# A change to a kernel

A Trainium2 kernel in raw Bass. Each change is traced through the code before it is run; then its result is given, and at the end why.

## The inputs

From the reference program:

~~~python
D_MODEL = 1024
BATCH = 1
SEQ = 256
DEPTH = 2
HEAD_DIM = 64
ROT_DIM = HEAD_DIM // 4
ROPE_THETA = 500000.0
DIL_GROUPS = ((128, 1), (512, 4), (2048, 16))
HEADS_PER_DIL_GROUP = 2
N_HEADS_A = len(DIL_GROUPS) * HEADS_PER_DIL_GROUP
N_HEADS_B = 6
N_HEADS_M = 4
MOBA_BLOCK = 256
MOBA_TOPK = 3
MOBA_Q_CHUNK = 32
N_MEM = 256
D_FF = 4 * D_MODEL
N_BRANCH = 3
WIDTH_A = N_HEADS_A * HEAD_DIM
WIDTH_A_OUT = HEADS_PER_DIL_GROUP * HEAD_DIM
WIDTH_B = N_HEADS_B * HEAD_DIM
WIDTH_M = N_HEADS_M * HEAD_DIM
D_IN = 3 * WIDTH_A + 3 * WIDTH_B + WIDTH_M + N_BRANCH * D_MODEL
RMS_EPS = 1e-6
NEG_INF = -1e30
DEPTH_2 = 1
GRID_W = 64
CTX_LEN = 256
MLA_HEADS = 8
QK_NOPE = 128
QK_ROPE = 64
V_DIM = 128
Q_LORA = 384
KV_LORA = 256
ROPE_BASE = 10000.0
ROPE_PAIRS = QK_ROPE // 4
Q_BLOCK = 128
ATTN_SCALE = (QK_NOPE + QK_ROPE) ** -0.5
MLA_WIDTH = MLA_HEADS * V_DIM
ML_HEADS = 4
ML_INNER = 1024
ML_HEAD_DIM = ML_INNER // ML_HEADS
QKV_BLOCK = 4
QKV_NBLK = ML_INNER // QKV_BLOCK
def setup_inputs(seed=0):
    out = dict(first_inputs(seed))
    for name, value in second_inputs(seed + 1).items():
        if name != "x":
            out[name + "_2"] = value
    return out
def setup_inputs(seed=0):
    import zlib
    import numpy as np
    out = dict(_drawn_inputs(seed))
    spreads = {}
    factors = {'norm_mix': 2.823,
     'norm_mem': 8.0,
     'ctx_2': 3.395,
     'b_mod_2': 3.679,
     'norm1_2': 8.0,
     'q_norm_2': 8.0,
     'w_uq_2': 3.277,
     'kv_norm_2': 8.0,
     'conv_b_2': 8.0,
     'w_gate_2': 2.681,
     'ml_norm_2': 47.966,
     'ml_skip_2': 8.0,
     'norm2_2': 8.0,
     'final_norm_2': 7.953}
    for name, (base, spread) in spreads.items():
        noise = np.random.default_rng([zlib.crc32(name.encode()), seed]).standard_normal(out[name].shape)
        drawn = base * np.exp(spread * noise) if base else spread * noise
        out[name] = jnp.asarray(drawn.astype(out[name].dtype))
    for name, factor in factors.items():
        out[name] = (out[name] * factor).astype(out[name].dtype)
    return out
~~~

## The kernel

This version passes the check below. Parts that the changes do not touch are left out, as marked.

~~~python
from contextlib import ExitStack
import numpy as np
import concourse.bass as bass
from concourse import mybir
ALU = mybir.AluOpType
ACT = mybir.ActivationFunctionType
F32 = mybir.dt.float32
F32R = mybir.dt.float32r
U32 = mybir.dt.uint32
AX_X = mybir.AxisListType.X
P = 128
D = 1024
# ... lines 13 to 29 left out
MH, MD = 4, 256
# ... lines 31 to 171 left out
def build(nc, w, out):
    at, _ = constants()
    start = {}
    with ExitStack() as ctx:
# ... lines 176 to 218 left out
        S = carve(16384, 3, 768)
# ... lines 220 to 237 left out
        psum = ctx.enter_context(nc.psum_tensor("psum", [P, 8, UN], F32))
# ... lines 239 to 338 left out
        v_most, v_last = carve(21504, 4 * MH - 1, MD + 1), carve(10816, MD + 1)
# ... lines 340 to 450 left out
        at_sb = sem("at_sb")
        raw_full = sem("raw_full")
        dec_v = sem("dec_v")
        dec_a = sem("dec_a")
        w_v = sem("w_v")
# ... lines 456 to 508 left out
            return ring[:, s, :, :] if s < R else more_slots[s - R]
        def columns_of(u, i):
            if ring_slot(u) == R + 15:
                a, _, part = parted[max(0, i - 1)]
                return part[:, UN * i - a:UN * i - a + UN]
            return slot(u).rearrange("p c n -> p (c n)")[:, UN * i:UN * i + UN]
        def landed(u):
            return slot_in[ring_slot(u)] if ring_slot(u) < R else more_in[ring_slot(u) - R]
        def slot_hi(u):
            return ring_hi[:, u % R1, :, :]
        def slot_lo(u):
            return ring_lo[:, u % R1, :, :]
        def unit_done(u):
            return R1 + u + 1
        def split_hi(act, l, u):
            act.wait_ge(slot_in[u % R1], l * (UNITS1 // R1) * 16 + 16 * (u // R1 + 1))
            act.wait_ge(slots_free, l * UNITS1 + unit_done(u - R1))
            c = SHORT.get(u, UC)
            act.activation(slot_hi(u)[:, 0:c, :], slot(u)[:, 0:c, :], ACT.Copy).then_inc(hi_sb, 1)
        def split2_hi(act, i):
            u, (c, n) = U_IN + i, SPLIT2[i]
            act.wait_ge(slot_in[u % R1], 16 * (u // R1 + 1))
            act.wait_ge(slots_free, unit_done(u - R1))
            act.activation(slot_hi(u)[:, 0:c, 0:n], slot(u)[:, 0:c, 0:n], ACT.Copy).then_inc(hi_sb, 1)
        def split2_lo(pool, i):
            u, (c, n) = U_IN + i, SPLIT2[i]
            pool.wait_ge(hi_sb, PIECES + DEPTH * len(SPLIT) + i + 1)
            pool.tensor_tensor(slot_lo(u)[:, 0:c, 0:n], slot(u)[:, 0:c, 0:n], slot_hi(u)[:, 0:c, 0:n].bitcast(F32), ALU.subtract)\
                .then_inc(lo_p, 1)
        def split_lo(eng, l, u):
            eng.wait_ge(hi_sb, PIECES + l * len(SPLIT) + SPLIT.index(u) + 1)
            done = lo_v if (l, u) in LO_VECTOR else lo_p
            c = SHORT.get(u, UC)
            eng.tensor_tensor(slot_lo(u)[:, 0:c, :], slot(u)[:, 0:c, :], slot_hi(u)[:, 0:c, :].bitcast(F32), ALU.subtract).then_inc(done, 1)
        block = ctx.enter_context(nc.Block())
        def chunks(a):
            return a.rearrange("(c p) n -> p c n", p=P)
        def layer_units(l):
            mkv, win, wpj = w["w_mem_kv"], w["w_in"], w["w_proj"]
            wo, up, dn = w["w_out"], w["w_up"], w["w_down"]
            first = [(0, 0), (1, 0), (0, 1), (1, 1)]
            def tiles(a, n0, n1):
                return [chunks(a[l, UN * kh:UN * kh + UN, UN * n:UN * n + UN]) for n in range(n0, n1) for kh in range(2)]
            def crossed(a):
                return [chunks(a[l, UN * kh:UN * kh + UN, UN * n:UN * n + UN]) for n, kh in first]
            src = crossed(win) + tiles(win, 2, 5)
            src += [chunks(mkv[l, UN * kh:UN * kh + UN, :]) for kh in range(2)]
            src += tiles(win, 5, 11)
            for n in range(2):
                src += [chunks(wpj[l, 0:512, UN * n:UN * n + UN]), chunks(wpj[l, 512:768, UN * n:UN * n + UN])]
            src += crossed(wo)
            src += crossed(up) + tiles(up, 2, 8)
            src += [chunks(dn[l, UN * kg:UN * kg + UN, UN * n:UN * n + UN]) for kg in range(8) for n in range(2)]
            assert len(src) == UNITS1
            return src
        def sync_block2(sp, load):
            win, wuq, wukv, wout = (w[n][0] for n in ("w_in_2", "w_uq_2", "w_ukv_2", "w_out_2"))
            def columns(a, c0, n):
                return [chunks(a[UN * kh:UN * kh + UN, c0:c0 + n]) for kh in range(2)]
            src = []
            for c0, n in IN_TILES:
                src += columns(win, c0, n)
            src += [chunks(wuq[:, 384 * n:384 * n + 384]) for n in range(4)]
            src += [chunks(wukv[:, UN * n:UN * n + UN]) for n in range(4)]
            src += [chunks(wout[UN * kh:UN * kh + UN, UN * n:UN * n + UN]) for kh in range(2) for n in range(2)]
            assert U_IN + len(src) == U_EX
            for i, s in enumerate(src):
                load(U_IN + i, s, unit_done(U_IN + i - R1))
            def expert_unit(i):
                half = i >= EX_WHOLE
                c, i = (i - EX_WHOLE) // EG, EX_WHOLE + (i - EX_WHOLE) % EG if half else i
                name, q, e = ("w_e_gate_2", "w_e_up_2", "w_e_down_2")[i % 48 // 16], i // 4 % 4, EG * (i // 48) + i % EG
                rows = w[name][0].rearrange("e (p q c) n -> e q p (c n)", p=P, q=4)[e, q]
                return rows[:, c * D:(c + 1) * D] if half else rows
            def first_free(s):
                if s == R + 14:
                    sp.wait_ge(vt_full, 4)
                elif s == R + 15:
                    sp.wait_ge(dec_v, 2 * MH)
                    sp.wait_ge(gb_full, 1)
                elif s == R + 3:
                    sp.wait_ge(sk_full, 2)
                elif s == R:
                    sp.wait_ge(raw_full, MH)
                elif s in (R + 1, R + 2):
                    sp.wait_ge(raw_full, 2 * MH)
                elif s == R + 4:
                    sp.wait_ge(num_full, MH - 1)
                elif s == R + 11:
                    sp.wait_ge(zg_sb, 6)
                elif s in (R + 5, R + 6, R + 7):
                    sp.wait_ge(num_full, MH)
                elif s in (R + 8, R + 9):
                    sp.wait_ge(turn_full, FULL + 6)
                elif s == R + 10:
                    sp.wait_ge(slots_free, unit_done(U_OUT + 1))
                elif s == R + 12:
                    sp.wait_ge(lg_full, 2)
                elif s == R + 13:
                    sp.wait_ge(norm_a, NORM_A + 7)
                elif s < R:
                    sp.wait_ge(slots_free, unit_done(U_OUT + s % R1))
            for i in EX_ORDER:
                u, src = U_EX + i, expert_unit(i)
                first_free(EX_FIRST[i])
                if EX_FIRST[i] == R + 15:
                    for a, b, part in parted:
                        sp.dma_start(part, src[:, a:b]).then_inc(landed(u), 16)
                else:
                    sp.dma_start(slot(u).rearrange("p c n -> p (c n)"), src).then_inc(landed(u), 16)
            def expert_pair(i):
                name, h, e = ("w_e_gate_2", "w_e_up_2", "w_e_down_2")[i % 48 // 16], i // 8 % 2, EG * (i // 48) + i % EG
                return w[name][0].rearrange("e (p h m) n -> e h p (m n)", p=P, h=2)[e, h]
            def pair_place(u):
                s = ring_slot(u)
                if s < R:
                    return ring[:, s:s + 2, :, :].rearrange("p r c n -> p (r c n)")
                return arena[:, MORE_AT[s - R]:MORE_AT[s - R] + 2 * UC * UN]
            sp.wait_ge(o2_half, 3)
            for half in range(2):
                for load, held in EX_LATE[:2]:
                    if half:
                        sp.wait_ge(slots_free, unit_done(U_EX + held))
                    for i in load:
                        u, cs = U_EX + i, slice(half * D, half * D + D)
                        sp.dma_start(slot(u).rearrange("p c n -> p (c n)")[:, cs], expert_unit(i)[:, cs]).then_inc(landed(U_EX + load[0]), 16)
            for load, held in EX_LATE[2:]:
                u = U_EX + load[0]
                sp.wait_ge(slots_free, unit_done(U_EX + held))
                if len(load) == 2:
                    sp.dma_start(pair_place(u), expert_pair(load[0])).then_inc(landed(u), 16)
                else:
                    src = expert_unit(load[0])
                    sp.dma_start(slot(u).rearrange("p c n -> p (c n)")[:, 0:src.shape[1]], src).then_inc(landed(u), 16)
            for t in range(TT):
                sp.wait_ge(fin_v, t + 1)
                if t == 1:
                    sp.wait_ge(norm_a, NORM_A + 14)
                sp.dma_start(out.rearrange("b (t p) d -> p (b t) d", p=P)[:, t, :], xn[:, t, :]).then_inc(out_done, 16)
            sp.wait_ge(out_done, 16 * TT)
        def tensor_block2(pe, unit_ready, product, tokens, tile_of, to_features, split_product, keep_busy):
            def kv_low(t):
                return lambda k: kvlT_lo[k][:, t * P:(t + 1) * P]
            def banks(outs, hi, lo, u, n, kc, between=None):
                unit_ready(u)
                for b, t in outs:
                    if between and t == 2:
                        between()
                    last = split_product(psum[:, b, 0:n], tokens(hi, t), lo(t), 0, u, nk=kc, n=n)
                last.then_inc(slots_free, 1)
            outs = {0: ((4, 2), (5, 3)), 1: ((6, 2), (7, 3)), 2: ((0, 2), (1, 3)), 3: ((2, 2), (3, 3)),
                    4: ((0, 0), (1, 1), (2, 2), (3, 3)), 5: ((4, 2), (5, 3)), 6: ((2, 2), (3, 3)),
                    7: ((0, 2), (1, 3)), 8: ((2, 2), (3, 3)), 9: ((0, 2), (1, 3))}
            def input_half(i, kh, banks):
                n, u = IN_TILES[i][1], U_IN + 2 * i + kh
                unit_ready(u)
                for b, t in banks:
                    last = split_product(psum[:, b, 0:n], tokens(hT2_hi, t), tokens(hT2_lo, t), UC * kh, u, n=n,
                                         start=kh == 0, stop=kh == 1)
                return last
            def input_tile(i):
                for kh in range(2):
                    input_half(i, kh, outs[i]).then_inc(slots_free, 1)
            def xm_unit(i, kh, tokens_, to, opens, closes, between=None):
                u = U_IN + 2 * i + kh
                unit_ready(u)
                for c in range(4):
                    if c == 2 and between:
                        between()
# ... lines 678 to 848 left out
                        pe.wait_ge(t2_sb, i - 1)
                    for b in range(4):
                        last = pe.transpose(psum[:, 2 + i % 2, b * P:(b + 1) * P], prob[:, i % 2, b * P:(b + 1) * P], ident)
                    last.then_inc(t2_full, 1)
                if j in MAPS and MAPS[j][0] == 0:
                    pe.wait_ge(qt_v, 8)
                    round_map(j)
                if j >= 2:
                    i = j - 2
                    pe.wait_ge(t2_sb, i + 1)
                    if i == 0:
                        pe.wait_ge(qt_v, 7)
                    if i >= 2:
                        pe.wait_ge(y2_sb, i - 1)
                    for b in range(4):
                        last = pe.matmul(psum[:, 4 + i % 2, 0:VD], probT[:, i % 2, b, :], v_tok[:, b, i // TT, :],
                                         start=b == 0, stop=b == 3)
                    last.then_inc(y2_full, 1)
            def values(t):
                for c in range(KC):
                    f = 2 + P * (t % 2)
                    last = pe.matmul(flat[t % 2][:, c * P:(c + 1) * P], xm[:, c, t // 2, f:f + P], bd[2][:, c, :],
                                     start=True, stop=True)
                last.then_inc(vt_full, 1)
            def mapped(half, db):
                for c in range(4 * half, 4 * half + 4):
                    last = pe.matmul(flat[db][:, c % 4 * T:(c % 4 + 1) * T], qk_map[:, c, :], xc[half][:, c % 4, 1, :], start=True, stop=True)
                last.then_inc(p_full, 1)
            def turn_skip(t):
                for c in range(KC):
                    last = pe.transpose(flat[2][:, c * P:(c + 1) * P], skipped[:, c, t * P:(t + 1) * P], ident)
                last.then_inc(sk_full, 1)
            def gates(i):
                for j in range(4):
                    c = 4 * (i % 2) + j
                    feat = xm[:, c, :, 2:2 + T] if i < 2 else xc[i % 2][:, j, :, :]
                    last = pe.matmul(psum[32 * j:32 * j + 32, 6, :], gate_map[:, 1 - i // 2, c, :], feat, start=i == 0, stop=i == 3)
                return last
            pe.wait_ge(map_sb, 6)
            gates(0)
            gates(1)
            values(0)
            values(1)
            pe.wait_ge(xc_sb, 2)
            gates(2)
            pe.wait_ge(xc_sb, 4)
            gates(3).then_inc(gp_full, 1)
            pe.wait_ge(skip_sb, 2)
            pe.wait_ge(y2_sb, NJ2)
            turn_skip(0)
            pe.wait_ge(gp_sb, 1)
            pe.matmul(psum[0:8, 7, :], const("sel_f"), gp, start=True, stop=True).then_inc(gr_full, 1)
            pe.matmul(psum[0:8, 6, :], const("sel_i"), gp, start=True, stop=True).then_inc(gr_full, 1)
            pe.wait_ge(vt_sb, 1)
            mapped(0, 0)
            pe.wait_ge(sk_sb, 1)
            mapped(1, 2)
            pe.wait_ge(vt_sb, 2)
            values(3)
            pe.wait_ge(p_sb, 1)
            values(2)
            pe.wait_ge(p_sb, 2)
            turn_skip(1)
            pe.wait_ge(gr_v, 9)
            for d in range(2):
                for t in range(4):
                    last = pe.transpose(psum[:, 6, 32 * d + 8 * t:32 * d + 8 * t + 8], (af, ab)[d][:, t * P:(t + 1) * P],
                                        ident[0:8, 0:8])
            last.then_inc(at_full, 1)
            def decay_rows(h):
                if h >= 2:
                    pe.wait_ge(dec_a, 10 * (h - 1))
                for d in range(2):
                    r = 4 * d + h
                    last = pe.matmul(psum[:, 2 + h % 2, d * T:(d + 1) * T], ident[0:8, r:r + 1].to_broadcast([8, P]),
                                     (Gf, Gb)[d][:, T:2 * T], start=True, stop=True)
                last.then_inc(raw_full, 1)
            def raw_scores(h):
                for s in range(4):
                    for k in range(2):
                        c = 2 * h + k
                        last = pe.matmul(flat[0][:, s * T:(s + 1) * T], xc[c // 4][:, c % 4, s // 2, s % 2 * P:(s % 2 + 1) * P], pF[:, c, :],
                                         start=k == 0, stop=k == 1)
                last.then_inc(raw_full, 1)
            pe.wait_ge(vt_a, 2)
            pe.wait_ge(blk_in, 176)
            for k in range(KC):
                last = pe.matmul(psum[:, 7, 4 * NE:4 * NE + P], shift2[:, k:k + 1].to_broadcast([P, P]), small[:, 32 * k:32 * k + P],
                                 start=k == 0, stop=k == KC - 1)
            last.then_inc(lg_full, 1)
            pe.wait_ge(gr_v, 12)
            decay_rows(0)
            raw_scores(0)
            pe.wait_ge(gr_v, 14)
            pe.wait_ge(rt_v, 1)
            for d in range(2):
                for t in range(TT):
                    c0 = 16 * d + 8 * t
                    last = pe.transpose(psum[:, 7, c0:c0 + 8], lf[:, d * T + t * P:d * T + (t + 1) * P], ident[0:8, 0:8])
            last.then_inc(at_full, 1)
            pe.wait_ge(vt_sb, 2)
            pe.wait_ge(cleared, 7)
            def spread(q, j):
                for i in range(2):
                    col = ident[:, 32 * (j + i):32 * (j + i) + 1].to_broadcast([P, P])
                    last = pe.matmul(psum[:, 2 + i, :], col, modrow[:, mod_at[q], :], start=True, stop=True)
                last.then_inc(gb_full, 1)
            def turn_gated(half, db):
                for k in range(4):
                    for t in range(TT):
                        c = 4 * half + k
                        last = pe.transpose(flat[db][:, k * T + t * P:k * T + (t + 1) * P], gated[:, t, c * P:(c + 1) * P], ident)
                last.then_inc(turn_full, 1)
            for h in range(MH):
                if h + 1 < MH:
                    decay_rows(h + 1)
                if h == 0:
                    pe.wait_ge(at_sb, 3)
                    keep_busy(6, 4)
                pe.wait_ge(w_v, 4 * h + 4)
                if h + 1 < MH:
                    raw_scores(h + 1)
                else:
                    pe.wait_ge(dec_a, 10 * MH)
                    spread(1, 0)
                if h == 0:
                    pe.wait_ge(at_sb, 3)
                    pe.wait_ge(sk_sb, 2)
                    pe.wait_ge(rt_v, 1)
                for t in range(TT):
                    if h == MH - 1 and t == 1:
                        pe.wait_ge(mix_v, 8)
                        turn_gated(0, 0)
                    if h:
                        pe.wait_ge(h_v, 8 * h - 2 + 2 * t)
                    for d in range(2):
                        src = [s for s in range(4) if s < 2 or (s - 2 <= t if d == 0 else s - 2 >= t)]
                        for s in src:
                            last = pe.matmul(psum[:, 4 + 2 * d + t, 0:MD + 1], decays[h % 2][:, d, s, t * P:(t + 1) * P],
                                             v_most[:, MH * s + h, :] if MH * s + h < 4 * MH - 1 else v_last, start=s == src[0], stop=s == src[-1])
                last.then_inc(num_full, 1)
            def out_unit(n, kh, between=None):
                u = U_OUT + 2 * kh + n
                unit_ready(u)
                for t in range(TT):
                    if t == 1 and between:
                        between()
                    last = split_product(DB[1 + n][:, t, :], tokens(hT_hi, t), tokens(gatedT_lo[kh], t), UC * kh, u, start=kh == 0, stop=kh == 1)
                    if n == 1 and kh == 1 and t == 0:
                        last.then_inc(o2_half, 1)
                last.then_inc(slots_free, 1)
            def gated_rest():
                pe.wait_ge(mix_v, 16)
                turn_gated(1, 3)
            pe.wait_ge(gb_sb, 1)
            pe.wait_ge(turn_lo, 18 * DEPTH + 1)
            out_unit(0, 0)
            pe.wait_ge(h_v, 8 * MH)
            out_unit(1, 0, gated_rest)
            pe.wait_ge(turn_lo, 18 * DEPTH + 2)
            def turn_token(t, db):
                for half in range(2):
                    for k in range(4 * half, 4 * half + 4):
                        last = pe.transpose(flat[db][:, k * P:(k + 1) * P], eighths(x[:, t, :], k), ident)
                    last.then_inc(turn_full, 1)
            def logits(t, half):
                for k in range(4 * half, 4 * half + 4):
                    last = pe.matmul(psum[:, t, 0:P], hT[:, k, t * P:(t + 1) * P], small[:, 32 * k:32 * k + P], start=k == 0, stop=k == KC - 1)
                return last
            for t, n in ((0, 0), (0, 1), (1, 0), (1, 1)):
                u = U_OUT + 2 + n
                gated_low = lambda k, t=t: gatedT_lo[1][:, k - UC, t * P:(t + 1) * P]
                if t == 0:
                    unit_ready(u)
                if t and n:
                    pe.wait_ge(x2_v, 4)
                    pe.wait_ge(rt_v, 2)
                    turn_token(0, 0)
                last = split_product(DB[1 + n][:, t, :], tokens(hT_hi, t), gated_low, UC, u, start=False, stop=True)
                last.then_inc(slots_free if t else o2_half, 1)
            pe.wait_ge(turn_a, TURN_A + 10)
            logits(0, 0)
            logits(0, 1)
            pe.wait_ge(x2_v, 8)
            turn_token(1, 3)
            pe.wait_ge(turn_a, TURN_A + 11)
            logits(1, 0)
            pe.wait_ge(turn_v, TURN_V + 10)
            logits(1, 1).then_inc(lg_full, 1)
            keep_busy(2, 8)
            pe.wait_ge(rt_v, 8)
            for t in range(TT):
                last = pe.transpose(psum[0:NE, 0, t * P:(t + 1) * P], aff[:, t, :], ident)
            last.then_inc(lg_full, 1)
            keep_busy(6, 14)
            pe.wait_ge(top_v, 8)
            for t in range(TT):
                last = pe.transpose(psum[:, 1, t * NE:(t + 1) * NE], affT[:, t * P:(t + 1) * P], ident[0:NE, 0:NE])
            last.then_inc(sl_full, 1)
            pe.wait_ge(top_v, 9)
            before_all = const("ones")[:, 0:1].to_broadcast([P, P])
            pe.matmul(psum[:, 2, 0:NE], const("upto"), chosen[:, 0, :], start=True, stop=True)
# ... lines 1051 to 1107 left out
            keep_busy(0, 3)
# ... lines 1109 to 1152 left out
        def vector_block2(dve, x_features):
# ... lines 1154 to 1297 left out
            low_queries(1)
            dve.wait_ge(qt_full, 4)
            dve.tensor_copy(qpT[:, 4:8, :], flat[0].rearrange("p (h t) -> p h t", h=4)).then_inc(qt_v, 1)
            kv_tile(2)
            early_taps(18, 20)
            low_part(3, kpT_lo[:, :], psum[:, 2, :], kpT_hi[:, :])
            low_keys(0, 2)
            kv_tile(3)
            late = [20]
            NJ2 = H2 * TT
            dve.wait_ge(xt_sb, 8)
            dve.wait_ge(cleared, 4)
            for j in range(NJ2 + 2):
                if j < NJ2:
                    dve.wait_ge(s2_full, j + 1)
                    dve.tensor_reduce(mx2[:, j:j + 1], psum[:, j % 2, :], AX_X, ALU.max, negate=True).then_inc(s2_v, 1)
                    dve.wait_ge(s2_v, 2 * j + 1)
                    dve.tensor_scalar(nmx2[:, j:j + 1], mx2[:, j:j + 1], SCALE2, None, ALU.mult).then_inc(s2_v, 1)
                    if j < 3:
                        low_keys(1 + j, 1 + j)
                    for _ in range(0 if j < 3 else ROUND_TAPS.get(j, 1)):
                        tap(late[0] // TAPS, late[0] % TAPS)
                        late[0] += 1
                if j >= 2:
                    i = j - 2
                    h, t = i // TT, i % TT
                    dve.wait_ge(e2_sb, i + 1)
                    dve.reciprocal(rden2[:, i:i + 1], den2[:, i:i + 1]).then_inc(r2_v, 1)
                    dve.wait_ge(r2_v, i + 1)
                    dve.wait_ge(y2_full, i + 1)
                    v = gated[:, t, h * VD:(h + 1) * VD]
                    dve.wait_ge(sig_sb, 6)
                    dve.scalar_tensor_tensor(out=v, in0=psum[:, 4 + i % 2, 0:VD], scalar=rden2[:, i:i + 1], in1=v,
                                             op0=ALU.mult, op1=ALU.mult).then_inc(y2_sb, 1)
            def value_tile(t):
                dve.wait_ge(vt_full, t + 1)
                dve.tensor_copy(v_most[:, MH * t:MH * t + MH, 0:MD], flat[t % 2].rearrange("p (h d) -> p h d", h=MH)).then_inc(vt_sb, 1)
            def add_skip(t):
                v = skipped_tok[t]
                dve.wait_ge(sk_sb, t + 1)
                dve.wait_ge(skip_sb, 2 * t + 2)
                dve.tensor_tensor(v, v, zg[:, t, :], ALU.mult).then_inc(skip_sb, 1)
                dve.wait_ge(skip_sb, 2 * t + 3)
                dve.wait_ge(y2_sb, NJ2)
                dve.tensor_tensor(gated[:, t, :], gated[:, t, :], v, ALU.add).then_inc(skip_sb, 1)
            def scale_gates(h0, t):
                cs = slice(MD * h0, MD * h0 + 2 * MD)
                dve.wait_ge(rows_in, 48)
                dve.tensor_tensor(zg[:, t, cs], zg[:, t, cs], ml_row[:, cs], ALU.mult).then_inc(zg_sb, 1)
            value_tile(0)
            value_tile(1)
            dve.wait_ge(gp_full, 1)
            dve.tensor_copy(gp, psum[:, 6, :]).then_inc(gp_sb, 1)
            dve.wait_ge(gr_full, 1)
            dve.wait_ge(b_in, 64)
            n = [0]
            def step(ins):
                ins.then_inc(gr_v, 1)
                n[0] += 1
                dve.wait_ge(gr_v, n[0])
            step(dve.tensor_scalar(Ff, psum[0:8, 7, :], b_if[0:8, 1:2], None, ALU.add))
            step(dve.scalar_tensor_tensor(out=Fb, in0=Ff, scalar=-1.0, in1=Ff, op0=ALU.mult, op1=ALU.max))
            dve.wait_ge(gr_full, 2)
            step(dve.tensor_scalar(gi, psum[0:8, 6, :], b_if[0:8, 0:1], None, ALU.add))
            dve.wait_ge(gr_a, 2)
            step(dve.scalar_tensor_tensor(out=lf, in0=Ff, scalar=0.0, in1=Fb, op0=ALU.min, op1=ALU.subtract))
            back = lambda v, a, b: v[:, a:b][:, ::-1]
            step(dve.tensor_tensor_scan(out=Ff, data0=lf, data1=lf, initial=0.0, op0=ALU.add, op1=ALU.min))
            step(dve.tensor_tensor_scan(out=back(Fb, 0, T), data0=back(lf, 0, T), data1=back(lf, 0, T), initial=0.0,
                                        op0=ALU.add, op1=ALU.min))
            step(dve.tensor_tensor_scan(out=back(Fb, T, 2 * T), data0=back(lf, T, 2 * T), data1=back(lf, T, 2 * T),
                                        initial=Fb[:, 0:1], op0=ALU.add, op1=ALU.min))
            step(dve.tensor_tensor(af, gi, Ff, ALU.subtract))
            step(dve.tensor_tensor(ab, gi, Fb, ALU.subtract))
            step(dve.tensor_tensor_scan(out=Gf, data0=af, data1=af, initial=0.0, op0=ALU.max, op1=ALU.max))
            step(dve.tensor_tensor_scan(out=back(Gb, 0, T), data0=back(ab, 0, T), data1=back(ab, 0, T), initial=0.0,
                                        op0=ALU.max, op1=ALU.max))
            step(dve.tensor_tensor_scan(out=back(Gb, T, 2 * T), data0=back(ab, T, 2 * T), data1=back(ab, T, 2 * T),
                                        initial=Gb[:, 0:1], op0=ALU.max, op1=ALU.max))
            step(dve.tensor_tensor(lf[:, 0:T], Ff[:, T:2 * T], Gf[:, T:2 * T], ALU.add))
            step(dve.tensor_tensor(lf[:, T:2 * T], Fb[:, T:2 * T], Gb[:, T:2 * T], ALU.add))
            masks = [const("before"), const("after")]
            def mask_rows(h):
                dve.wait_ge(raw_full, 2 * h + 1)
                dve.wait_ge(vt_full, 4)
                if h:
                    dve.wait_ge(dec_a, 10 * h)
                for d in range(2):
                    g = psum[:, 2 + h % 2, d * T:(d + 1) * T].rearrange("p (t n) -> p t n", t=TT)
                    dve.tensor_tensor(masked[:, d, :, :], g, masks[d].unsqueeze(1).to_broadcast([P, TT, P]), ALU.add).then_inc(dec_v, 1)
            def low_out(i):
                u = U_OUT + i
                dve.wait_ge(hi_sb, PIECES + DEPTH * len(SPLIT) + u - U_IN + 1)
                dve.tensor_tensor(slot_lo(u), slot(u), slot_hi(u).bitcast(F32), ALU.subtract).then_inc(lo_v, 1)
            def weights(h):
                low_out(h)
                if h == MH - 2:
                    scale_gates(0, 0)
                    scale_gates(2, 0)
                if h == MH - 1:
                    head_means(slice(0, 4), 4)
                    scale_gates(0, 1)
                dve.wait_ge(raw_full, 2 * h + 2)
                dec = [decays[h % 2][:, d, :, :].rearrange("p s t -> p (s t)") for d in range(2)]
                for d, a, b in ((0, 0, 768), (0, 896, 1024), (1, 0, 640), (1, 768, 1024)):
                    dve.wait_ge(dec_a, 10 * h + 5 * d + 5)
                    dve.scalar_tensor_tensor(out=dec[d][:, a:b], in0=flat[0][:, a:b], scalar=MD ** -0.5, in1=dec[d][:, a:b],
                                             op0=ALU.mult, op1=ALU.mult).then_inc(w_v, 1)
            def head_means(heads, ready):
                dve.wait_ge(hn_a, ready)
                dve.tensor_scalar(hst[:, 1, heads], hst[:, 0, heads], 1.0 / MD, EPS, ALU.mult, ALU.add).then_inc(mix_v, 1)
            def head_gates(h0, ready, mv):
                heads = slice(TT * h0, TT * h0 + 4)
                dve.wait_ge(hn_a, ready)
                dve.reciprocal(hst[:, 3, heads], hst[:, 2, heads]).then_inc(mix_v, 1)
                dve.wait_ge(mix_v, mv)
                dve.wait_ge(zg_sb, 5 + h0 // 2)
                for h in (h0, h0 + 1):
                    for t in range(TT):
                        v = h_tok[:, t, h * MD:(h + 1) * MD]
                        dve.scalar_tensor_tensor(out=v, in0=v, scalar=hst[:, 3, 2 * h + t:2 * h + t + 1],
                                                 in1=zg[:, t, h * MD:(h + 1) * MD], op0=ALU.mult, op1=ALU.mult).then_inc(mix_v, 1)
            def head_sums(h0, mv):
                cs = slice(MD * h0, MD * h0 + 2 * MD)
                for t in range(TT):
                    dve.wait_ge(mix_v, mv)
                    dve.tensor_tensor(gated[:, t, cs], gated[:, t, cs], h_tok[:, t, cs], ALU.add).then_inc(mix_v, 1)
            def low_gated(half, src):
                k = slice(4 * half, 4 * half + 4)
                dve.tensor_tensor(gatedT_lo[half][:, :, :], src.rearrange("p (k t) -> p k t", k=4), hT_hi[:, k, :].bitcast(F32), ALU.subtract).then_inc(turn_lo, 1)
            dve.wait_ge(lg_full, 1)
            dve.tensor_copy(router_row, psum[:, 7, 4 * NE:5 * NE]).then_inc(rt_v, 1)
            mask_rows(0)
            weights(0)
            for h in range(MH):
                if h + 1 < MH:
                    mask_rows(h + 1)
                    weights(h + 1)
                if h < TT:
                    add_skip(h)
                if h == 0:
                    dve.wait_ge(at_sb, 3)
                if h == MH - 1:
                    scale_gates(2, 1)
                    dve.wait_ge(turn_a, TURN_A + 9)
                    low_gated(0, flat[0])
                dve.wait_ge(num_full, h + 1)
                hv = 8 * h
                dve.tensor_copy(dens[:, 0, :], psum[:, 4:8, MD]).then_inc(h_v, 1)
                dve.wait_ge(h_v, hv + 1)
                dve.scalar_tensor_tensor(out=dens[:, 1, :], in0=dens[:, 0, :], scalar=-1.0, in1=dens[:, 0, :],
                                         op0=ALU.mult, op1=ALU.max).then_inc(h_v, 1)
                dve.wait_ge(h_v, hv + 2)
                dve.tensor_tensor(dens[:, 2, :].rearrange("p (d t) -> p d t", d=2),
                                  dens[:, 1, :].rearrange("p (d t) -> p d t", d=2), em[:, :, :, h], ALU.max).then_inc(h_v, 1)
                dve.wait_ge(h_v, hv + 3)
                dve.reciprocal(dens[:, 3, :], dens[:, 2, :]).then_inc(h_v, 1)
                dve.wait_ge(h_v, hv + 4)
                for t in range(TT):
                    if h == MH - 2 and t == 1:
                        head_gates(0, 5, 2)
                        head_sums(0, 6)
                    v = h_tok[:, t, h * MD:(h + 1) * MD]
                    dve.tensor_scalar(v, psum[:, 4 + t, 0:MD], dens[:, 3, t:t + 1], None, ALU.mult).then_inc(h_v, 1)
                    dve.wait_ge(h_v, hv + 5 + 2 * t)
                    dve.scalar_tensor_tensor(out=v, in0=psum[:, 6 + t, 0:MD], scalar=dens[:, 3, 2 + t:3 + t], in1=v,
                                             op0=ALU.mult, op1=ALU.add).then_inc(h_v, 1)
            head_means(slice(4, 8), 9)
            head_gates(2, 10, 10)
            head_sums(2, 14)
            dve.wait_ge(turn_full, FULL + 6)
            dve.tensor_copy(hT_hi[:, 4:8, :], flat[3].rearrange("p (k t) -> p k t", k=4)).then_inc(turn_v, 1)
            dve.wait_ge(turn_v, TURN_V + 9)
            low_gated(1, flat[3])
            dve.wait_ge(blk_in, 176)
            dve.scalar_tensor_tensor(out=amp2, in0=scale2, scalar=1.0, op0=ALU.add, op1=ALU.mult, in1=gain2).then_inc(mod_sb, 1)
            dve.wait_ge(mod_sb, MOD_SUMS + 4)
            dve.tensor_tensor(wr[:, :, 0:NE], wr[:, :, 0:NE], amp2.unsqueeze(2).to_broadcast([P, KC, NE]), ALU.mult).then_inc(rt_v, 1)
            dve.wait_ge(gb_sb, 1)
            for i, (t, half) in enumerate(((0, 0), (0, 1), (1, 0), (1, 1))):
                cs = slice(half * UN, (half + 1) * UN)
                if t == 0:
                    dve.wait_ge(o2_half, half + 1)
                else:
                    dve.wait_ge(slots_free, unit_done(U_OUT + 2 + half))
                if i:
                    dve.wait_ge(x2_v, 2 * i)
                dve.tensor_tensor(x_tmp[:, t, :], DB[1 + half][:, t, :], g_row1[:, cs], ALU.mult).then_inc(x2_v, 1)
# ... lines 1486 to 1600 left out
        def scalar_block2(act):
# ... lines 1602 to 1742 left out
            for i, t in enumerate((3, 2)):
                act.wait_ge(vt_full, i + 3)
                heads = MH if t < 3 else MH - 1
                v = flat[t % 2].rearrange("p (h d) -> p h d", h=MH)
                last = act.activation(v_most[:, MH * t:MH * t + heads, 0:MD], v[:, 0:heads, :], ACT.Copy)
                if heads < MH:
# ... lines 1749 to 1753 left out
            act.activation(aT.rearrange("p d t r -> p (d t r)"), psum[:, 6, 0:64], ACT.Copy).then_inc(at_sb, 1)
            act.wait_ge(at_sb, 1)
            for h in range(MH):
# ... lines 1757 to 1770 left out
                if h == 0:
                    act.wait_ge(at_full, 2)
                    for d in range(2):
                        v = psum[:, 7, 16 * d:16 * d + 16].rearrange("p (t r) -> p t r", t=TT)[:, :, 4 * d:4 * d + 4]
                        act.activation(em[:, d, :, :], v, ACT.Exp, scale=-1.0).then_inc(at_sb, 1)
                if h + 1 < MH:
                    high_parts(U_OUT - U_IN + h + 1, U_OUT - U_IN + h + 1)
                if h == MH - 1:
                    act.activation(root_soon, amp1[:, 0, 0:1], ACT.Sqrt).then_inc(at_sb, 1)
# ... lines 1780 to 1788 left out
            squares_of(act, MH - 1)
# ... lines 1790 to 1808 left out
            act.activation(exp_ahead, amp1[:, 0, 0:1], ACT.Exp).then_inc(at_sb, 1)
# ... lines 1810 to 1859 left out
        def squares_of(act, h):
            act.wait_ge(h_v, 8 * h + 8)
            for t in range(TT):
                i = 2 * h + t
                if i:
                    act.wait_ge(hn_a, i + (h >= MH - 2))
# ... lines 1866 to 1965 left out
        def _(pe):
# ... lines 1967 to 2007 left out
            def keep_busy(bank, count):
                for _ in range(count):
                    pe.matmul(psum[:, bank, 0:P], ident, ident, start=True, stop=True)
# ... lines 2011 to 2043 left out
            keep_busy(6, 4)
# ... lines 2045 to 2242 left out
            tensor_block2(pe, unit_ready, product, tokens, tile_of, to_features, split_product, keep_busy)
# ... lines 2244 to 2694 left out
~~~

## The check

Each version is built for the chip and then run in the instruction-level simulator with its race detector on. The run must end, and the outputs must be finite and agree with the reference within bounds. A version can fail by a data race, a semaphore race, a deadlock, NaN or inf, wrong values, a read of memory that it has not written, or a refusal by the build. The simulator fills memory that was never written with NaN and refuses most reads of bytes that still belong to an earlier tile.

## Change 1, to the kernel above

~~~diff
--- before.py
+++ after.py
@@ -589,9 +589,9 @@
                 elif s == R + 3:
                     sp.wait_ge(sk_full, 2)
                 elif s == R:
-                    sp.wait_ge(raw_full, MH)
+                    sp.wait_ge(raw_full, 3 * MH // 2)
                 elif s in (R + 1, R + 2):
-                    sp.wait_ge(raw_full, 2 * MH)
+                    sp.wait_ge(raw_full, 3 * MH)
                 elif s == R + 4:
                     sp.wait_ge(num_full, MH - 1)
                 elif s == R + 11:
@@ -929,7 +929,8 @@
                         c = 2 * h + k
                         last = pe.matmul(flat[0][:, s * T:(s + 1) * T], xc[c // 4][:, c % 4, s // 2, s % 2 * P:(s % 2 + 1) * P], pF[:, c, :],
                                          start=k == 0, stop=k == 1)
-                last.then_inc(raw_full, 1)
+                    if s >= 2:
+                        last.then_inc(raw_full, 1)
             pe.wait_ge(vt_a, 2)
             pe.wait_ge(blk_in, 176)
             for k in range(KC):
@@ -1378,7 +1379,7 @@
             step(dve.tensor_tensor(lf[:, T:2 * T], Fb[:, T:2 * T], Gb[:, T:2 * T], ALU.add))
             masks = [const("before"), const("after")]
             def mask_rows(h):
-                dve.wait_ge(raw_full, 2 * h + 1)
+                dve.wait_ge(raw_full, 3 * h + 1)
                 dve.wait_ge(vt_full, 4)
                 if h:
                     dve.wait_ge(dec_a, 10 * h)
@@ -1397,9 +1398,9 @@
                 if h == MH - 1:
                     head_means(slice(0, 4), 4)
                     scale_gates(0, 1)
-                dve.wait_ge(raw_full, 2 * h + 2)
                 dec = [decays[h % 2][:, d, :, :].rearrange("p s t -> p (s t)") for d in range(2)]
                 for d, a, b in ((0, 0, 768), (0, 896, 1024), (1, 0, 640), (1, 768, 1024)):
+                    dve.wait_ge(raw_full, 3 * h + (2 if b <= 768 else 3))
                     dve.wait_ge(dec_a, 10 * h + 5 * d + 5)
                     dve.scalar_tensor_tensor(out=dec[d][:, a:b], in0=flat[0][:, a:b], scalar=MD ** -0.5, in1=dec[d][:, a:b],
                                              op0=ALU.mult, op1=ALU.mult).then_inc(w_v, 1)
~~~

### Trace

1. The diff, hunk by hunk.
 - `first_free`: slot R waits `raw_full` 3·MH//2 = 6 (was 4). Slots R+1 and R+2 wait 12 (was 8).
 - `raw_scores`: the increment moves inside the `s` loop, under `if s >= 2`, so each head gives two. The target is `flat[0]`.
 - `mask_rows`: waits 3h+1 (was 2h+1).
 - `weights`: the single wait 2h+2 goes. Each of four pieces now waits 3h+2 if `b <= 768`, else 3h+3.

2. Counts. The tensor queue runs `decay_rows(0)`, `raw_scores(0)`, then for each h `decay_rows(h + 1)` and `raw_scores(h + 1)`. New values: decay 1, scores 2 and 3; decay 4, scores 5 and 6; decay 7, scores 8 and 9; decay 10, scores 11 and 12. `mask_rows` wants 1, 4, 7, 10, each the decay of its own head. The old wait of 4 was the end of `raw_scores(1)`, which is now 6. The old 8 was the end of `raw_scores(3)`, which is now 12. All are met exactly, and both printed producers are matmuls on one queue, which the Trainium skill ("TensorE: Matmul & The Clock Gate") says complete in program order. The printed counts are sound.

3. Could the new waits close a cycle? `raw_scores(h + 1)` follows `pe.wait_ge(w_v, 4 * h + 4)`. For h = 0 that is 4, the four pieces of `weights(0)`. Those need `raw_full` 2 and 3, both from `raw_scores(0)`, which stands before the wait. For h = 2 it is 12, from `weights(2)`, which needs 8 and 9, given by `raw_scores(2)`. The last, `weights(3)`, needs 11 and 12 from `raw_scores(3)`. No printed cycle. `decay_rows` and `mask_rows` keep their `dec_a` waits.

4. Which bytes does each increment cover? T is 256 (SEQ) and a bank is 512 fp32. `flat[0]` is indexed up to column 1024. The 1024 columns of one score set span two banks: s = 0 writes 0:256 and s = 1 writes 256:512, both in the first bank; s = 2 writes 512:768 and s = 3 writes 768:1024, both in the second. At 3h+2, columns 0:768 are complete. Piece (0, 0, 768) reads 0:768 and piece (1, 0, 640) reads 0:640, both already written. Pieces ending at 1024 wait 3h+3. So by address every value is final when read, and a stale value is not the danger.

5. Is the bank free as well? After the s = 2 increment the tensor queue goes straight on to the two s = 3 matmuls, k = 0 and k = 1, writing columns 768:1024. Vector piece (0, 0, 768) reads `flat[0][:, 0:768]`, whose last 256 columns are in the same bank, on the same 128 partitions. The Trainium skill ("PSUM — Partial Sum Buffer") states that a TensorE write and a VectorE read in one bank and quadrant collide even at disjoint columns, and that guarding goes by bank and quadrant, not by address. Piece (1, 0, 640) touches 512:640 and has the same exposure. An increment after s = 1 would have matched the bank edge; the one after s = 2 does not.

6. Does another wait order the s = 3 matmuls before that read? For h = 1, the other wait is `dve.wait_ge(dec_a, 15)`. The decays come partly from `masked`, which `mask_rows(1)` writes after `raw_full` 4, an increment that stands before `raw_scores(1)`. `low_out(1)` waits on `hi_sb`. The vector queue between carries no wait on a later tensor result. On the tensor side, `raw_scores(1)` waits `w_v` 4, the pieces of head 0; nothing there waits for head 1. Most of the scalar lines that raise `dec_a` are left out. A reuse wait there for `decays[h % 2]` would need at most `num_full` h-1, whose matmuls stand before `raw_scores(h)` on the queue, so such a wait would not cover s = 3 either.

7. Does the slow decay path hide it? Scalar work may make `dec_a` arrive late, after s = 3 has ended in time. That is a matter of timing, not an order: for h = 1 the tensor engine may start `raw_scores(1)` late, after `w_v` 4, while the decays of head 1 depend only on `mask_rows(1)`. The middle trip h = 2 and the last, h = 3, have the same shape, through `w_v` 8 and 12.

8. Remaining places. The w_v count stays at four per head. `flat[0]` is rewritten only after all four pieces. The first-bank part of each early read is safe, as s = 0 and s = 1 precede the s = 2 increment. Operands, engines and space are unchanged.

9. The counts hold and the values read are final. The fault expected first is an unordered pair in the second bank of `flat[0]`: the s = 3 score matmuls against the vector read of 0:768 (then 0:640), released at 3h+2. The forecast is a race report for a PSUM bank conflict; the residual doubt is the unprinted `dec_a` producers and whether the two accesses meet in time.

Verdict before the run: it fails with a data race (chance of passing: 10 in 100).

### Result

The version failed with a data race.

~~~text
PsumBankConflict: PSUM bank conflict (core 0): DVE READ(psum) and the earlier PE WRITE(psum) both use PSUM bank 1, partitions 0-31, and nothing orders them: the earlier instruction is PE instruction #5041 and engine DVE is only synchronized with PE instructions through #5039.
Prior Instruction I-6309 :  PE Matmult out=[dt.float32@psum_set+768:[[4096, 128], [1, 256]]] in=[dt.float32@arena_set+13568:[[29696, 128], [1, 256]], dt.float32@arena_set+28544:[[29696, 128], [1, 128]]] start_tensor_calc=False stop_tensor_calc=True tile_size=(128, 128) tile_position=(0, 0)  update:S[raw_full]++1
Current Instruction I-9052 : DVE TensorScalarPtr wait:S[dec_a]>=5 out=[dt.float32@arena_set+17408:[[29696, 128], [1, 768]]] in=[dt.float32@psum_set:[[4096, 128], [1, 768]], 0.0625, dt.float32@arena_set+17408:[[29696, 128], [1, 768]]] op0=AluOpType.mult reverse0=False op1=AluOpType.mult reverse1=False apply_transpose=False is_tensor_scalar_addr=False is_scalar_tensor_tensor=True is_tensor_tensor_scan=False negate_second_output=False  update:S[w_v]++1
~~~

## Trying a fix

Step 5 found it. PE #5041 is head 0's s = 3, k = 1 matmul at 768; DVE's read of 0:768 is ordered only through #5039, s = 2's last. The early release must follow s = 1 and the early piece end at 512; (1, 0, 640) must wait for 3.

~~~diff
--- before.py
+++ after.py
@@ -930,5 +930,5 @@
                         last = pe.matmul(flat[0][:, s * T:(s + 1) * T], xc[c // 4][:, c % 4, s // 2, s % 2 * P:(s % 2 + 1) * P], pF[:, c, :],
                                          start=k == 0, stop=k == 1)
-                    if s >= 2:
+                    if s % 2:
                         last.then_inc(raw_full, 1)
             pe.wait_ge(vt_a, 2)
@@ -1400,9 +1400,11 @@
                     scale_gates(0, 1)
                 dec = [decays[h % 2][:, d, :, :].rearrange("p s t -> p (s t)") for d in range(2)]
-                for d, a, b in ((0, 0, 768), (0, 896, 1024), (1, 0, 640), (1, 768, 1024)):
-                    dve.wait_ge(raw_full, 3 * h + (2 if b <= 768 else 3))
+                for d, a, b in ((0, 0, 512), (0, 512, 768), (0, 896, 1024), (1, 0, 640), (1, 768, 1024)):
+                    dve.wait_ge(raw_full, 3 * h + (2 if b == 512 else 3))
                     dve.wait_ge(dec_a, 10 * h + 5 * d + 5)
-                    dve.scalar_tensor_tensor(out=dec[d][:, a:b], in0=flat[0][:, a:b], scalar=MD ** -0.5, in1=dec[d][:, a:b],
-                                             op0=ALU.mult, op1=ALU.mult).then_inc(w_v, 1)
+                    last = dve.scalar_tensor_tensor(out=dec[d][:, a:b], in0=flat[0][:, a:b], scalar=MD ** -0.5, in1=dec[d][:, a:b],
+                                                    op0=ALU.mult, op1=ALU.mult)
+                    if b > 512:
+                        last.then_inc(w_v, 1)
             def head_means(heads, ready):
                 dve.wait_ge(hn_a, ready)
~~~

The early piece reads only the first bank, finished at 3h+2; every piece touching the second waits for 3h+3, after s = 3. Each head still gives two score increments and four of w_v, so all printed counts but 3h+2 keep their meaning. The new risk is the early piece without an increment: its completion must be covered by the next piece on the same in-order vector queue. A left-out wait on raw_full is a smaller doubt. A pass is likely. Chance of passing: 85 in 100.

The patched version passed the check.

The pass bears out the bank-edge cure in the simulator; the patched version was not run on a chip. It keeps an early piece, now 0:512, and gives up early columns 512:768. Read as directly after s = 1, "must follow s = 1" is too strong: 0:512 shares no bank with s = 3, so a release after s = 2 would serve. "(1, 0, 640) must wait for 3" adds nothing: (0, 896, 1024) already waited for that.

## Why change 1 failed

The deciding rule is from the Trainium skill on PSUM: a TensorE write and a VectorE read of one bank and quadrant at once collide, even at disjoint columns. Before the change one increment after all four groups, met by the wait for 2h + 2, protected these reads. A chip is exposed too: if the accesses overlap, the skill gives `PSUM_COLLISION` and mostly wrong data for the reader.

The trace in hindsight. The forecast before the first run was right. Step 5 decided it, by setting the increment after s = 2 against the bank edge. Step 5 is false in "Piece (1, 0, 640) touches 512:640 and has the same exposure", and step 9 repeats it with "(then 0:640), released at 3h+2". Piece (0, 896, 1024) precedes it on the vector queue and waits 3h+3, so only piece (0, 0, 768) is exposed. Step 7 is false in "depend only on `mask_rows(1)`": head 1's scalar work also stands behind `act.wait_ge(at_full, 2)`, whose transposes precede `raw_scores(1)`, so no cover follows. Step 6 rested partly on left-out `dec_a` lines. The result settles that doubt for head 0, where `dec_a` 5 did not order the s = 3 matmuls before the read.

To carry over. When a completion increment on a PSUM result is split so that a reader can start early, check that every matmul write to a bank and quadrant that the early read touches is ordered before or after that read, and follow the reader's own queue to see which later pieces an earlier wait already covers.
